# PSUM bank placement and semaphore waits in the routing and expert-unit phases, and the width of the convolution-tap copy

A Trainium2 kernel in raw Bass, reviewed for correctness before it was run.

## The reference

~~~python
import math
import jax, jax.numpy as jnp
from jax import lax
import numpy as np
D_MODEL = 1024
BATCH = 1
SEQ = 256
DEPTH = 1
D_CONV = D_MODEL
CONV_WIDTH = 31
N_HEADS = 8
HEAD_DIM = 64
V_DIM = 2 * HEAD_DIM
ROT_DIM = HEAD_DIM // 4
ROPE_THETA = 500000.0
Q_BLOCK = 128
QK_W = N_HEADS * 2 * HEAD_DIM
V_W = N_HEADS * V_DIM
N_EXPERTS = 32
TOP_K = 4
D_FF = D_MODEL
SWIGLU_ALPHA = 1.702
SWIGLU_LIMIT = 7.0
EPS = 1e-6
IN_COLS = 2 * D_CONV + 2 * QK_W + V_W + 2 * D_MODEL
kernel_name = 'hybrid_conformer_diffattn_moe_block'
def rms_norm(x, g):
    xf = x.astype(jnp.float32)
    y = xf * lax.rsqrt(jnp.mean(xf * xf, axis=-1, keepdims=True) + EPS)
    return (y * g.astype(jnp.float32)).astype(x.dtype)
def layer_norm(x, g, b):
    xf = x.astype(jnp.float32)
    mu = jnp.mean(xf, axis=-1, keepdims=True)
    var = jnp.mean(jnp.square(xf - mu), axis=-1, keepdims=True)
    y = (xf - mu) * lax.rsqrt(var + EPS)
    return (y * g.astype(jnp.float32) + b.astype(jnp.float32)).astype(x.dtype)
def rope_tables(positions):
    inv = ROPE_THETA ** (-jnp.arange(0, ROT_DIM, 2, dtype=jnp.float32) / ROT_DIM)
    ang = positions.astype(jnp.float32)[..., None] * inv
    return jnp.cos(ang)[:, :, None, None, :], jnp.sin(ang)[:, :, None, None, :]
def partial_rope(t, cos, sin):
    rot, rest = t[..., :ROT_DIM], t[..., ROT_DIM:]
    x1, x2 = rot[..., :ROT_DIM // 2], rot[..., ROT_DIM // 2:]
    rot = jnp.concatenate([x1 * cos - x2 * sin, x2 * cos + x1 * sin], axis=-1)
    return jnp.concatenate([rot.astype(t.dtype), rest], axis=-1)
def conformer_conv(u_glu, conv_w, conv_b, ln_g, ln_b, w_out, b_out):
    a, gt = jnp.split(u_glu, 2, axis=-1)
    u = a * jax.nn.sigmoid(gt)
    u = lax.conv_general_dilated(
        u, conv_w[:, None, :], window_strides=(1,),
        padding=[(CONV_WIDTH - 1, 0)],
        dimension_numbers=('NWC', 'WIO', 'NWC'),
        feature_group_count=D_CONV) + conv_b
    u = jax.nn.silu(layer_norm(u, ln_g, ln_b))
    return u @ w_out + b_out
def diff_attention(q, k, v, lam, lam_init, subln_g):
    B, S = q.shape[0], q.shape[1]
    nb = S // Q_BLOCK
    scale = HEAD_DIM ** -0.5
    qb = q.reshape(B, nb, Q_BLOCK, N_HEADS, 2, HEAD_DIM).transpose(1, 0, 2, 3, 4, 5)
    k_pos = jnp.arange(S)
    def block(args):
        qi, i = args
        s = jnp.einsum('bqhcd,bkhcd->bhcqk', qi, k,
                       preferred_element_type=jnp.float32) * scale
        q_pos = i * Q_BLOCK + jnp.arange(Q_BLOCK)
        causal = k_pos[None, :] <= q_pos[:, None]
        p = jax.nn.softmax(jnp.where(causal, s, -jnp.inf), axis=-1)
        a = p[:, :, 0] - lam * p[:, :, 1]
        return jnp.einsum('bhqk,bkhe->bqhe', a.astype(v.dtype), v)
    o = lax.map(block, (qb, jnp.arange(nb)))
    o = o.transpose(1, 0, 2, 3, 4).reshape(B, S, N_HEADS, V_DIM)
    o = rms_norm(o, subln_g) * (1.0 - lam_init)
    return o.reshape(B, S, V_W)
def mixer(h, cos, sin, w_in, conv_w, conv_b, conv_ln_g, conv_ln_b, w_conv_out, b_conv_out,
          q_norm_g, k_norm_g, lambda_q1, lambda_k1, lambda_q2, lambda_k2, lam_init,
          subln_g, w_attn_out, b_gate, w_o):
    B, S = h.shape[0], h.shape[1]
    u = h @ w_in
    c0 = 2 * D_CONV
    u_conv, q, k, v, g = jnp.split(
        u, [c0, c0 + QK_W, c0 + 2 * QK_W, c0 + 2 * QK_W + V_W], axis=-1)
    y_conv = conformer_conv(u_conv, conv_w, conv_b, conv_ln_g, conv_ln_b, w_conv_out, b_conv_out)
    q = partial_rope(rms_norm(q.reshape(B, S, N_HEADS, 2, HEAD_DIM), q_norm_g), cos, sin)
    k = partial_rope(rms_norm(k.reshape(B, S, N_HEADS, 2, HEAD_DIM), k_norm_g), cos, sin)
    v = v.reshape(B, S, N_HEADS, V_DIM)
    lam = (jnp.exp(jnp.sum(lambda_q1 * lambda_k1).astype(jnp.float32))
           - jnp.exp(jnp.sum(lambda_q2 * lambda_k2).astype(jnp.float32)) + lam_init)
    y_attn = diff_attention(q, k, v, lam, lam_init, subln_g) @ w_attn_out
    g_conv, g_attn = jnp.split(jax.nn.sigmoid(g + b_gate), 2, axis=-1)
    return (g_conv * y_conv + g_attn * y_attn) @ w_o
def moe(h, w_router, b_router, w_up, b_up, w_down, b_down):
    B, S, D = h.shape
    t = h.reshape(B * S, D)
    logits = (t @ w_router + b_router).astype(jnp.float32)
    top_vals, top_idx = lax.top_k(logits, TOP_K)
    wts = jax.nn.softmax(top_vals, axis=-1)
    combine = jnp.sum(jax.nn.one_hot(top_idx, N_EXPERTS, dtype=jnp.float32) * wts[..., None],
                      axis=1).astype(t.dtype)
    y = jnp.zeros_like(t)
    for e in range(N_EXPERTS):
        gu = t @ w_up[e] + b_up[e]
        glu = jnp.minimum(gu[:, 0::2], SWIGLU_LIMIT)
        lin = jnp.clip(gu[:, 1::2], -SWIGLU_LIMIT, SWIGLU_LIMIT)
        act = glu * jax.nn.sigmoid(SWIGLU_ALPHA * glu) * (lin + 1.0)
        y = y + combine[:, e:e + 1] * (act @ w_down[e] + b_down[e])
    return y.reshape(B, S, D)
def setup_inputs(seed: int = 0) -> dict:
    key = jax.random.key(seed)
    ks = jax.random.split(key, 32)
    f32 = jnp.float32
    L = DEPTH
    def nrm(k, shape, scale):
        return jax.random.normal(k, shape, f32) * scale
    return {
        'x': nrm(ks[0], (BATCH, SEQ, D_MODEL), 1.0),
        'c': nrm(ks[1], (BATCH, D_MODEL), 1.0),
        'positions': (jnp.arange(SEQ, dtype=jnp.int32)[None, :]
                      + jax.random.randint(ks[2], (BATCH, 1), 0, 1024, dtype=jnp.int32)),
        'w_ada': nrm(ks[3], (L, D_MODEL, 6 * D_MODEL), 0.5 * D_MODEL ** -0.5),
        'b_ada': nrm(ks[4], (L, 6 * D_MODEL), 0.02),
        'norm1_g': 1.0 + nrm(ks[5], (L, D_MODEL), 0.1),
        'w_in': nrm(ks[6], (L, D_MODEL, IN_COLS), D_MODEL ** -0.5),
        'conv_w': nrm(ks[7], (L, CONV_WIDTH, D_CONV), CONV_WIDTH ** -0.5),
        'conv_b': nrm(ks[8], (L, D_CONV), 0.02),
        'conv_ln_g': 1.0 + nrm(ks[9], (L, D_CONV), 0.1),
        'conv_ln_b': nrm(ks[10], (L, D_CONV), 0.02),
        'w_conv_out': nrm(ks[11], (L, D_CONV, D_MODEL), D_CONV ** -0.5),
        'b_conv_out': nrm(ks[12], (L, D_MODEL), 0.02),
        'q_norm_g': 1.0 + nrm(ks[13], (L, HEAD_DIM), 0.1),
        'k_norm_g': 1.0 + nrm(ks[14], (L, HEAD_DIM), 0.1),
        'lambda_q1': nrm(ks[15], (L, HEAD_DIM), 0.1),
        'lambda_k1': nrm(ks[16], (L, HEAD_DIM), 0.1),
        'lambda_q2': nrm(ks[17], (L, HEAD_DIM), 0.1),
        'lambda_k2': nrm(ks[18], (L, HEAD_DIM), 0.1),
        'subln_g': 1.0 + nrm(ks[19], (L, V_DIM), 0.1),
        'w_attn_out': nrm(ks[20], (L, V_W, D_MODEL), V_W ** -0.5),
        'b_gate': nrm(ks[21], (L, 2 * D_MODEL), 0.02),
        'w_o': nrm(ks[22], (L, D_MODEL, D_MODEL), D_MODEL ** -0.5),
        'norm2_g': 1.0 + nrm(ks[23], (L, D_MODEL), 0.1),
        'w_router': nrm(ks[24], (L, D_MODEL, N_EXPERTS), D_MODEL ** -0.5),
        'b_router': nrm(ks[25], (L, N_EXPERTS), 0.01),
        'w_up': nrm(ks[26], (L, N_EXPERTS, D_MODEL, 2 * D_FF), D_MODEL ** -0.5),
        'b_up': nrm(ks[27], (L, N_EXPERTS, 2 * D_FF), 0.02),
        'w_down': nrm(ks[28], (L, N_EXPERTS, D_FF, D_MODEL), D_FF ** -0.5),
        'b_down': nrm(ks[29], (L, N_EXPERTS, D_MODEL), 0.02),
    }
def reference(x, c, positions, w_ada, b_ada, norm1_g, w_in, conv_w, conv_b, conv_ln_g, conv_ln_b,
              w_conv_out, b_conv_out, q_norm_g, k_norm_g, lambda_q1, lambda_k1, lambda_q2, lambda_k2,
              subln_g, w_attn_out, b_gate, w_o, norm2_g, w_router, b_router, w_up, b_up, w_down, b_down):
    cos, sin = rope_tables(positions)
    c_act = jax.nn.silu(c)
    for l in range(DEPTH):
        lam_init = 0.8 - 0.6 * math.exp(-0.3 * l)
        mod = (c_act @ w_ada[l] + b_ada[l])[:, None, :]
        shift1, scale1, gate1, shift2, scale2, gate2 = jnp.split(mod, 6, axis=-1)
        h = rms_norm(x, norm1_g[l]) * (1.0 + scale1) + shift1
        x = x + gate1 * mixer(h, cos, sin, w_in[l], conv_w[l], conv_b[l], conv_ln_g[l], conv_ln_b[l],
                              w_conv_out[l], b_conv_out[l], q_norm_g[l], k_norm_g[l],
                              lambda_q1[l], lambda_k1[l], lambda_q2[l], lambda_k2[l], lam_init,
                              subln_g[l], w_attn_out[l], b_gate[l], w_o[l])
        h = rms_norm(x, norm2_g[l]) * (1.0 + scale2) + shift2
        x = x + gate2 * moe(h, w_router[l], b_router[l], w_up[l], b_up[l], w_down[l], b_down[l])
    return x
_drawn_inputs = setup_inputs
def setup_inputs(seed=0):
    import zlib
    import numpy as np
    out = dict(_drawn_inputs(seed))
    spreads = {}
    factors = {'conv_b': 6.231,
     'conv_ln_g': 3.539,
     'conv_ln_b': 8.0,
     'b_conv_out': 6.887,
     'q_norm_g': 4.637,
     'k_norm_g': 5.349,
     'lambda_q1': 6.327,
     'lambda_k1': 8.0,
     'lambda_q2': 6.476,
     'lambda_k2': 8.0,
     'subln_g': 2.964,
     'b_gate': 8.0,
     'b_router': 4.571,
     'b_up': 8.0,
     'b_down': 8.0}
    for name, (base, spread) in spreads.items():
        noise = np.random.default_rng([zlib.crc32(name.encode()), seed]).standard_normal(out[name].shape)
        drawn = base * np.exp(spread * noise) if base else spread * noise
        out[name] = __import__('jax').numpy.asarray(drawn.astype(out[name].dtype))
    for name, factor in factors.items():
        out[name] = (out[name] * factor).astype(out[name].dtype)
    return out
~~~

## The kernel before

This version read memory that it had not written, or went out of bounds:

~~~text
RuntimeError: Attempt to read data for psum tensor bank2 (id: 3) accessed memory that's partially uninitialized
~~~

Parts that the change does not touch are left out, as marked.

~~~python
import math
from contextlib import ExitStack
import concourse.bass as bass
from concourse import mybir
F32 = mybir.dt.float32
BF16 = mybir.dt.bfloat16
I32 = mybir.dt.int32
U32 = mybir.dt.uint32
ALU = mybir.AluOpType
ACT = mybir.ActivationFunctionType
AX = mybir.AxisListType.X
P = 128
T = 256
TT = T // P
D = 1024
KD = D // P
NB = 512
HEADS = 8
HD = 64
VD = 128
ROT = 16
HALF = ROT // 2
THETA = 500000.0
TAPS = 31
PAD = TAPS - 1
EXPERTS = 32
TOPK = 4
SLOTS = 32
UCOLS = 64
GROUPS = P // SLOTS
CHUNKS = 6
EPS = 1e-6
PARTS = 5
MEAN_AT, VAR_AT = 2, 4
ALPHA = 1.702
LIMIT = 7.0
LAM_INIT = 0.2
SUBLN = 1.0 - LAM_INIT
BLOCKF = KD * NB
RING = 6
NSLOT = 11
GATE_SLOT, VALUE_SLOT, HEAD_SLOT, CONV_SLOT, SMALL_SLOT = 6, 7, 8, 9, 10
SLOT_ORDER = (0, VALUE_SLOT, 1, HEAD_SLOT, 2, 3, CONV_SLOT, GATE_SLOT, 4, 5, SMALL_SLOT)
MASKED = -1e30
ROUTED = 4096.0
TWO_PI = 6.283185307179586
TWO_PI_HI = 6.28125
TWO_PI_MID = 0.0019350051879882812
TWO_PI_LO = 3.0199159819567e-07
ROUND = 12582912.0
PI_F = 3.1415925
def build(nc, x, c, positions, w_ada, b_ada, norm1_g, w_in, conv_w, conv_b, conv_ln_g, conv_ln_b,
# ... lines 53 to 55 left out
    with ctx:
        def sb(name, shape, dt=F32):
            return ctx.enter_context(nc.sbuf_tensor(name, shape, dt))
        def sem(name):
            return ctx.enter_context(nc.semaphore(name))
        W = sb("weights", [P, NSLOT * BLOCKF])
# ... lines 62 to 113 left out
        actT = area_q[:, 768:1024].rearrange("p (r s) -> p r s", r=2)
        xg = area_q[:, 1024:1280]
        combT = area_q[0:EXPERTS, 512:512 + T]
        rankT = area_q[0:EXPERTS, 768:768 + T // 2].bitcast(BF16)
# ... lines 118 to 121 left out
        pick = area_k[:, 0:TT * SLOTS].rearrange("p (t s) -> p t s", t=TT)
        pickw = area_k[:, 64:64 + TT * P].rearrange("p (t s) -> p t s", t=TT)
        junk = area_k[:, 64:64 + NB]
        lgT_sb = area_k[:, 64:64 + T]
# ... lines 126 to 149 left out
        maskb = small([P, 3 * P], BF16)
        ones = small([P, P])
        ones_b = small([P, P], BF16)
        wr = small([P, KD, EXPERTS])
        wr_sum = small([P, EXPERTS])
        b2 = small([P, EXPERTS])
        esum = small([P, EXPERTS])
        mod2 = small([P, 2, KD])
        thr = small([EXPERTS, T // SLOTS])
        above = small([EXPERTS, T // SLOTS])
        pos0 = small([P, TT])
        h_ss = small([P, 2, TT])
        h_bias = small([P, TT])
        upper = small([P, TT, T], BF16)
        cT = small([P, KD])
        c_sig = small([P, KD])
        c_act = small([P, KD, 32])
        convw = small([P, 2, P])
        cols = small([P, 48])
        mod1 = small([P, 2, KD])
        lam = small([P, 8])
        pos_i = small([P, TT], I32)
        pos_f = small([P, TT])
        inv_f = small([P, HALF])
        eps = small([P, 1])
        ssq = small([P, 16])
        rstd = small([P, 16])
        qk_ss = small([P, 2, 8])
        aT = small([P, 384])
        smax = small([P, 2, 4])
# ... lines 180 to 195 left out
        PS = [ctx.enter_context(nc.psum_tensor(f"bank{i}", [P, NB], F32)) for i in range(8)]
        UP, GX, DOWN, TR = PS[0], PS[1], PS[2], PS[3]
        Y = [[PS[4], PS[5]], [PS[6], PS[7]]]
# ... lines 199 to 216 left out
        conv_done, csq_ready, ln_ready, sw_sig, swish_ready = (
            sem(n) for n in ("conv_done", "csq_ready", "ln_ready", "sw_sig", "swish_ready"))
        gate_ready, mixed, h_sq, h_rms, ws_ready, b2_done, pos0_ready = (
            sem(n) for n in ("gate_ready", "mixed", "h_sq", "h_rms", "ws_ready", "b2_done", "pos0_ready"))
        lg_ready, tw_ready, routed_ready, comb_ready, m_ready, oh_ready, units_ready = (
            sem(n) for n in ("lg_ready", "tw_ready", "routed_ready", "comb_ready", "m_ready",
# ... lines 223 to 229 left out
        UP_DONE, DOWN_DONE = chunk_used[3], chunk_used[5]
# ... lines 231 to 255 left out
        SHIFT = (RING - len(blocks)) % RING
# ... lines 257 to 294 left out
        CONV_USE = use_of["conv", 0]
        QK_USE = use_of["qk", 0]
        V_USE = use_of["v", 0]
        QKT_USE = use_of["qkT", 0]
        ADA_USE = [use_of["ada", 0], use_of["ada", 1]]
        YC_USE = [use_of["y_conv", i] for i in range(4)]
        OT_USE = use_of["oT", 0]
        YA_USE = use_of["y_attn", 0]
        MT_USE = use_of["mixT", 0]
        WO_USE = use_of["w_o", 0]
        M2T_USE = [use_of["mod2T", i] for i in range(2)]
        X1T_USE = [use_of["x1T", i] for i in range(4)]
        LGT_USE, LG_USE, RK_USE, GA_USE, END_USE, CT_USE, UN_USE = (
            use_of[n, 0] for n in ("lgT", "logits", "rank", "gather", "ends", "combT", "units"))
        assert GA_USE % 4 == 1
        MEAN_USE, VAR_USE = use_of["mean", 0], use_of["var", 0]
# ... lines 311 to 335 left out
        def freed(eng, use):
            eng.wait_ge(bank_free[use % 4], use // 4 + 1)
        def fill(pe, use):
            if use >= 4:
                pe.wait_ge(bank_free[use % 4], use // 4)
        block = ctx.enter_context(nc.Block())
        @block.sync
        def _(sp):
            sp.dma_start(cT[:], c.rearrange("b (p k) -> p (b k)", k=KD)).then_inc(in_c, 16)
            for n, src in enumerate(blocks):
# ... lines 346 to 353 left out
                for half in range(parts_of(n)):
                    pair = parts_of(n) == 2
                    sp.dma_start(dst[:, :, T * half:T * half + T] if pair else dst,
                                 src[:, :, half, :] if pair else src).then_inc(blk_full[place(n)], 16)
            def load_chunk(e, j):
                if j < 4:
# ... lines 360 to 370 left out
            load_chunk(0, 2)
            sp.wait_ge(ebias_ready, 3 * PARTS)
            load_chunk(0, 3)
            for i in range(2):
# ... lines 375 to 477 left out
        MADE = 1 + 1 + 1 + 1 + 2 + 1 + 2 * TT + 1 + 3 + 2 + (1 + 2) + (1 + 3) + 1 + 1 + HALF + 1
        @block.scalar
        def _(act_e):
# ... lines 481 to 534 left out
            for i in range(8):
# ... lines 536 to 540 left out
                s.activation(qk_ss[:, 1, :], qk_ss[:, 0, :], ACT.Sqrt, scale=1.0 / HD, bias=eps[:]).then_inc(glu_sig, 1)
            act_e.wait_ge(bias_step, PARTS)
            for i in range(4):
                full(act_e, V_USE + i)
                s.copy(v_tok[:, i % 2, NB * (i // 2):NB * (i // 2) + NB], bank(V_USE + i)[:, :]).then_inc(
                    bank_free[(V_USE + i) % 4], 1)
            for i in range(8):
                full(act_e, QKT_USE + i)
                dst = (qT if i < 4 else kT)[:, 2 * (i % 4):2 * (i % 4) + 2, :]
                s.copy(dst, bank(QKT_USE + i)[:, :].rearrange("p (h t) -> p h t", h=2)).then_inc(
                    bank_free[(QKT_USE + i) % 4], 1)
            def keep_aT(h):
                use = aT_use(h)
                full(act_e, use)
                s.copy(aT[:], bank(use)[:, 0:384]).then_inc(bank_free[use % 4], 1)
            def attended(h):
                use = o_use(h)
# ... lines 558 to 561 left out
            for h in range(HEADS):
                par = h % 2
                act_e.wait_ge(s_max, h + 1)
                for part in range(2):
                    sc = PS[4 + 2 * par + part]
                    for blk_q, (a, b) in enumerate(((0, P), (P, 3 * P))):
                        at = 2 * blk_q + part
                        s.activation(pr[:, par, part, a:b], sc[:, a:b], ACT.Exp, scale=HD ** -0.5,
                                     bias=smax[:, par, at:at + 1], accum_out=ssum[:, par, at:at + 1]).then_inc(exp_done, 1)
                if h:
                    keep_aT(h - 1)
                use = gate_use(h)
                full(act_e, use)
                s.copy(gates[:, h % 2, NB * (h // 2):NB * (h // 2) + NB], bank(use)[:, :]).then_inc(bank_free[use % 4], 1)
                if h:
                    attended(h - 1)
# ... lines 578 to 594 left out
                s.activation(gates[:, tt, :], gates[:, tt, :], ACT.Sigmoid).then_inc(gate_ready, 1)
            for i in range(4):
                full(act_e, OT_USE + i)
                s.activation(oT[:, 4 * (i % 2):4 * (i % 2) + 4, P * (i // 2):P * (i // 2) + P],
                             bank(OT_USE + i)[:, :].rearrange("p (k t) -> p k t", k=4), ACT.Copy,
                             scale=cols[:, 25:26]).then_inc(bank_free[(OT_USE + i) % 4], 1)
            for i in range(4):
                full(act_e, MT_USE + i)
                s.copy(mixT[:, 4 * (i % 2):4 * (i % 2) + 4, P * (i // 2):P * (i // 2) + P],
                       bank(MT_USE + i)[:, :].rearrange("p (k t) -> p k t", k=4)).then_inc(bank_free[(MT_USE + i) % 4], 1)
            def square(tt, half):
                freed(act_e, WO_USE + 2 * tt + half)
                s.activation(junk, x_tok[:, tt, NB * half:NB * half + NB], ACT.Square,
                             accum_out=h_ss[:, half, tt:tt + 1]).then_inc(h_sq, 1)
            def keep_x1T(i):
                tt, half = i // 2, i % 2
                full(act_e, X1T_USE[i])
                s.copy(x1T[:, 4 * half:4 * half + 4, P * tt:P * tt + P],
                       bank(X1T_USE[i])[:, :].rearrange("p (k t) -> p k t", k=4)).then_inc(bank_free[X1T_USE[i] % 4], 1)
            for i in range(3):
                square(i // 2, i % 2)
            for i in range(3):
                keep_x1T(i)
            square(1, 1)
            act_e.wait_ge(h_rms, 1)
            act_e.wait_ge(h_sq, 4)
            for tt in range(TT):
                s.activation(rstd2[:, tt:tt + 1], h_ss[:, 1, tt:tt + 1], ACT.Sqrt, scale=1.0 / D,
                             bias=h_bias[:, tt:tt + 1]).then_inc(h_rms, 1)
            full(act_e, LGT_USE)
            s.copy(lgT_sb, bank(LGT_USE)[:, 0:T]).then_inc(bank_free[LGT_USE % 4], 1)
            act_e.wait_ge(lg_ready, 1)
            s.activation(tw[:], topf[:], ACT.Exp).then_inc(tw_ready, 1)
            act_e.wait_ge(gathered, 1)
            s.copy(xg, GX[:, 0:T]).then_inc(xs_ready, 1)
            full(act_e, CT_USE)
            s.copy(combT, bank(CT_USE)[0:EXPERTS, 0:T]).then_inc(bank_free[CT_USE % 4], 1)
            act_e.wait_ge(units_ready, 2)
            count = act_e.value_load(unit_ends[0:1, EXPERTS - 1:EXPERTS], min_val=EXPERTS, max_val=UCOLS - 1)
            with act_e.Fori(0, count) as u:
                act_e.wait_ge(glu_ready, u + 1)
                s.activation(sg, glu, ACT.Sigmoid, scale=ALPHA).then_inc(sg_ready, 1)
                act_e.wait_ge(gathered, u + 2)
                s.copy(xg, GX[:, 0:T]).then_inc(xs_ready, 1)
                act_e.wait_ge(t_done, u + 1)
                s.copy(actT, TR[:, 0:T].rearrange("p (r s) -> p r s", r=2)).then_inc(actT_ready, 1)
                act_e.wait_ge(xt_done, u + 2)
                s.copy(Cmb, GX[:, 0:T]).then_inc(cmb_ready, 1)
            for tt in range(TT):
                act_e.wait_ge(combined, 2 * tt + 2)
                s.copy(x_tok[:, tt, NB:D], Y[tt][1][:, :]).then_inc(out_right, 1)
        @block.vector
        def _(dve):
            v = nc.vector
            n = 0
            def step(ins):
                nonlocal n
                n += 1
                ins.then_inc(dve_step, 1)
                dve.wait_ge(dve_step, n)
            step(v.memset(eps[:], EPS))
            step(v.memset(bias_f, 0.0))
            step(v.memset(ada_bias[:, 0, :], 0.0))
            v.memset(col_rows, 0.0).then_inc(zeroed, 1)
            dve.wait_ge(act_step, 1)
            v.tensor_tensor(c_act[:], c_sig[:].unsqueeze(2).to_broadcast([P, KD, 32]),
                            cT[:].unsqueeze(2).to_broadcast([P, KD, 32]), ALU.mult).then_inc(c_ready, 1)
            dve.wait_ge(x_ssq, TT + 1)
            step(v.reciprocal(rstd[:, 0:TT], rstd[:, 0:TT]))
            for tt in range(TT):
                v.tensor_scalar(h1[:, tt, :], x_tok[:, tt, :], rstd[:, tt:tt + 1], None, ALU.mult).then_inc(xn_ready, 1)
            full(dve, CWT_USE)
            v.tensor_copy(convw[:, :, :], bank(CWT_USE)[:, 0:2 * P].rearrange("p (a c) -> p a c", a=2)).then_inc(
                bank_free[CWT_USE % 4], 1)
            full(dve, CLT_USE)
            step(v.tensor_copy(cols[:], bank(CLT_USE)[:, 0:48]))
            v.tensor_scalar(cols[:, 25:26], cols[:, 24:25], SUBLN, None, ALU.mult).then_inc(bank_free[CLT_USE % 4], 1)
            dve.wait_ge(in_rows, 16)
            full(dve, M1_USE)
            v.tensor_tensor(modrow, bank(M1_USE)[:, :], ada_bias[:, 0, :], ALU.add).then_inc(bank_free[M1_USE % 4], 1)
            full(dve, MT1_USE)
            mod1T = bank(MT1_USE)[:, :].rearrange("p (j i r) -> p i j r", j=4, i=4)
            halves = mod1[:, :, :].rearrange("p s (i j) -> p s i j", i=2)
            step(v.tensor_copy(halves[:, 0, :, :], mod1T[:, 0:2, :, 0]))
            v.scalar_tensor_tensor(halves[:, 1, :, :], mod1T[:, 2:4, :, 0], 1.0,
# ... lines 680 to 686 left out
            def ada_row(gi):
                use = ADA_USE[gi]
                dve.wait_ge(in_rows2, 64)
                full(dve, use)
                v.tensor_tensor(modrow2[:, gi, :], bank(use)[:, :], ada_bias[:, 1 + gi, :], ALU.add).then_inc(bank_free[use % 4], 1)
            def glu_tile(k):
                use = CONV_USE + k
                dve.wait_ge(glu_sig, k + 1)
                v.tensor_tensor(u_conv[:, k, PAD:PAD + T], bank(use)[:, 0:T], sg_conv[:, k % 2, :],
                                ALU.mult).then_inc(bank_free[use % 4], 1)
            def tap(k, w):
                at = KD * w + k
                return convw[:, at // P, at % P:at % P + 1]
            def conv(pair, w0, w1):
                nonlocal n
                tiles = (2 * pair, 2 * pair + 1)
                if w0 == 0:
                    for k in tiles:
                        dve.wait_ge(bank_free[(CONV_USE + k) % 4], (CONV_USE + k) // 4 + 1)
                for w in range(w0, w1):
                    for k in tiles:
                        acc = conv_acc[:, k, :]
                        if w == 0:
                            ins = v.tensor_scalar(acc, u_conv[:, k, 0:T], tap(k, 0), cols[:, k:k + 1], ALU.mult, ALU.add)
                        else:
                            dve.wait_ge(dve_step, n if w == w0 or (w == TAPS - 1 and k == tiles[1]) else n - 1)
                            ins = v.scalar_tensor_tensor(acc, u_conv[:, k, w:w + T], tap(k, w), acc,
                                                         ALU.mult, ALU.add)
                        if w < TAPS - 1:
                            n += 1
                            ins.then_inc(dve_step, 1)
# ... lines 718 to 752 left out
            step(v.tensor_scalar(lam[:, 5:6], lam[:, 4:5], -LAM_INIT, None, ALU.add))
            conv(0, 16, TAPS)
            glu_tile(3)
            glu_tile(4)
# ... lines 757 to 867 left out
            step(v.tensor_tensor(shifted, wr[:], mod2[:, 0, :].unsqueeze(2).to_broadcast([P, KD, EXPERTS]), ALU.mult))
            step(v.tensor_reduce(wr_sum[:], shifted.rearrange("p k e -> p e k"), axis=AX, op=ALU.add))
            v.tensor_tensor(wr_sum[0:1, :], wr_sum[0:1, :], br_b[0:1, :], ALU.add).then_inc(ws_ready, 1)
            v.tensor_tensor(wr[:], wr[:], mod2[:, 1, :].unsqueeze(2).to_broadcast([P, KD, EXPERTS]), ALU.mult).then_inc(ws_ready, 1)
            dve.wait_ge(gate_ready, TT)
# ... lines 873 to 884 left out
            dve.wait_ge(mod_ready, 16 * 12)
            def add_branch(tt, half):
                use = WO_USE + 2 * tt + half
                cs = slice(NB * half, NB * half + NB)
                full(dve, use)
                step(v.tensor_tensor(bank(use)[:, :], bank(use)[:, :], gate1[:, cs], ALU.mult))
                v.tensor_tensor(x_tok[:, tt, cs], x_tok[:, tt, cs], bank(use)[:, :], ALU.add).then_inc(bank_free[use % 4], 1)
            for i in range(3):
                add_branch(i // 2, i % 2)
            dve.wait_ge(h_sq, 3)
            v.tensor_scalar(h_bias[:], h_ss[:, 0, :], 1.0 / D, EPS, ALU.mult, ALU.add).then_inc(h_rms, 1)
            step(v.tensor_copy(area_k[:, 2128:2128 + KD], mod2[:, 1, :]))
            step(v.tensor_copy(area_k[:, 2128 + KD:2128 + 2 * KD], mod2[:, 0, :]))
            add_branch(1, 1)
            full(dve, X1T_USE[3])
            v.tensor_copy(x1T[:, 4:8, P:2 * P], bank(X1T_USE[3])[:, :].rearrange("p (k t) -> p k t", k=4)).then_inc(
                bank_free[X1T_USE[3] % 4], 1)
            dve.wait_ge(h_rms, 1 + TT)
            step(v.reciprocal(rstd2, rstd2))
            step(v.tensor_copy(place_s, iota_s))
            dve.wait_ge(b2_done, 1)
            step(v.tensor_copy(b2[:], bank(LG_USE)[:, 2 * EXPERTS:3 * EXPERTS]))
            full(dve, LG_USE)
            for tt in range(TT):
                ins = v.scalar_tensor_tensor(lg[:, tt, :], bank(LG_USE)[:, EXPERTS * tt:EXPERTS * tt + EXPERTS], rstd2[:, tt:tt + 1],
                                             b2[:], ALU.mult, ALU.add)
            ins.then_inc(bank_free[LG_USE % 4], 1)
            freed(dve, LG_USE)
            for tt in range(TT):
                ins = v.max(top[:, tt, :], lg[:, tt, :])
            step(ins)
            for tt in range(TT):
                ins = v.max_index(topi[:, tt, :], top[:, tt, :], lg[:, tt, :])
            step(ins)
# ... lines 919 to 924 left out
            v.tensor_tensor(topf[:].rearrange("p (t k) -> p t k", t=TT), top[:, :, 0:TOPK],
                            top[:, :, 0:1].to_broadcast([P, TT, TOPK]), ALU.subtract).then_inc(lg_ready, 1)
            full(dve, RK_USE)
            v.tensor_scalar(pos0[:], bank(RK_USE)[:, T + 4:T + 4 + TT], -ROUTED, None, ALU.add).then_inc(pos0_ready, 1)
            step(v.tensor_copy(ecol[0:EXPERTS, 0:1], bank(RK_USE)[0:EXPERTS, T:T + 1]))
            dve.wait_ge(pos0_ready, 1)
            for tt in range(TT):
# ... lines 932 to 937 left out
            v.tensor_copy(m_col[:, 0:1], ecol[e, 1:2]).then_inc(m_ready, 1)
            v.tensor_scalar(rankT, bank(RK_USE)[0:EXPERTS, 0:T], -ROUTED, None, ALU.add).then_inc(bank_free[RK_USE % 4], 1)
            dve.wait_ge(tw_ready, 1)
            by_tile = tw[:].rearrange("p (t k) -> p t k", t=TT)
# ... lines 942 to 957 left out
            v.tensor_tensor(ubase, u_end[e, :], onehot[e, :], ALU.mult).then_inc(oh_ready, 1)
            def apply_mod(link, at, done):
                seen = GX[:, T:2 * T].rearrange("p (r g s) -> p r g s", r=2, g=GROUPS)
                to = xgT.rearrange("p r (g s) -> p r g s", g=GROUPS)
                link(v.tensor_tensor(to, seen, xg_scale.unsqueeze(3).to_broadcast([P, 2, GROUPS, SLOTS]), ALU.mult), at)
                v.tensor_tensor(to, to, xg_shift.unsqueeze(3).to_broadcast([P, 2, GROUPS, SLOTS]), ALU.add).then_inc(done, 1)
            dve.wait_ge(xt_done, 1)
            apply_mod(lambda ins, at: step(ins), 0, xm_ready)
            full(dve, UN_USE)
            b = bank(UN_USE)
            v.tensor_copy(upos, b[:, 0:TT * UCOLS].rearrange("p (t u) -> p t u", t=TT)).then_inc(units_ready, 1)
            v.tensor_copy(uwt, b[:, 128:128 + TT * UCOLS].rearrange("p (t u) -> p t u", t=TT)).then_inc(units_ready, 1)
            dve.wait_ge(units_ready, 2)
            v.memset(Cmb, 0.0).then_inc(cmb_ready, 1)
            v.memset(oe, 0.0).then_inc(oe_ready, 1)
            dve.wait_ge(ebias_ready, 3 * PARTS)
            def make_pick(u):
                for tt in range(TT):
                    ins = v.tensor_scalar(pick[:, tt, :], place_s[:, 0, :], upos[:, tt, bass.ds(u, 1)], rstd2[:, tt:tt + 1],
                                          ALU.is_equal, ALU.mult)
                ins.then_inc(pick_ready, 1)
            def make_sel(u):
                v.tensor_copy(sel, onehot[:, bass.ds(u, 1)].to_broadcast([3 * EXPERTS, SLOTS])).then_inc(sel_ready, 1)
            count = dve.value_load(unit_ends[0:1, EXPERTS - 1:EXPERTS], min_val=EXPERTS, max_val=UCOLS - 1)
            PER_UNIT = 3
            with dve.Fori(0, count) as u:
                def link(ins, k):
                    ins.then_inc(u_step, 1)
                    dve.wait_ge(u_step, u * PER_UNIT + k)
                dve.wait_ge(xt_done, u + 1)
                for tt in range(TT):
                    ins = v.tensor_scalar(pickw[:, tt, :], place_s.rearrange("p a s -> p (a s)"),
                                          upos[:, tt, bass.ds(u, 1)], uwt[:, tt, bass.ds(u, 1)],
                                          ALU.is_equal, ALU.mult)
                ins.then_inc(pickw_ready, 1)
                make_pick(u + 1)
                dve.wait_ge(UP_DONE, u + 1)
# ... lines 995 to 1002 left out
                make_sel(u + 1)
                dve.wait_ge(xt_done, u + 2)
                apply_mod(link, 3, xm_ready)
                dve.wait_ge(DOWN_DONE, u + 1)
# ... lines 1007 to 1011 left out
        def _(pe):
# ... lines 1013 to 1026 left out
            pe.wait_ge(in_cols, 16 * 9)
            rest = TAPS * KD - P
            t.transpose(bank(CWT_USE)[:, 0:P], convw_rows[:, 0, :], ident[:])
            t.transpose(bank(CWT_USE)[:, P:P + rest], convw_rows[0:rest, 1, :], ident[0:rest, 0:rest]).then_inc(bank_full[CWT_USE % 4], 1)
            t.transpose(bank(CLT_USE)[:, 0:40], col_rows[:, :], ident[0:40, 0:40])
            for r in range(2):
# ... lines 1033 to 1111 left out
            def attend(h):
# ... lines 1113 to 1119 left out
                t.matmul(o[:, VD:2 * VD], aT[:, P:2 * P], vh[:, 0, :], start=True, stop=False)
                t.matmul(o[:, VD:2 * VD], aT[:, 2 * P:3 * P], vh[:, 1, :], start=False, stop=True).then_inc(
                    bank_full[use % 4], 1)
            pe.wait_ge(bias_step, PARTS)
            for h in range(HEADS):
                par = h % 2
# ... lines 1126 to 1148 left out
                if h == MEAN_AT:
                    fill(pe, MEAN_USE)
                    pe.wait_ge(conv_sum, 1)
                    t.matmul(bank(MEAN_USE)[:, 0:T], ones[:], ln_std[:], start=True, stop=True).then_inc(
                        bank_full[MEAN_USE % 4], 1)
                if h == VAR_AT:
                    fill(pe, VAR_USE)
                    pe.wait_ge(conv_sum, 2)
                    t.matmul(bank(VAR_USE)[:, 0:T], ones[:], ln_std[:], start=True, stop=True).then_inc(
                        bank_full[VAR_USE % 4], 1)
            turn(HEADS - 1)
# ... lines 1160 to 1168 left out
            for i in range(4):
                use = OT_USE + i
                fill(pe, use)
                for k in range(4):
                    kk = 4 * (i % 2) + k
                    ins = t.transpose(bank(use)[:, P * k:P * k + P], o_tok[:, i // 2, P * kk:P * kk + P], ident[:])
                ins.then_inc(bank_full[use % 4], 1)
            conv_out(3)
# ... lines 1177 to 1182 left out
            for i in range(4):
                use = MT_USE + i
                pe.wait_ge(mixed, 3 + i // 2)
                fill(pe, use)
                for k in range(4):
                    kk = 4 * (i % 2) + k
                    ins = t.transpose(bank(use)[:, P * k:P * k + P], gates[:, i // 2, P * kk:P * kk + P], ident[:])
                ins.then_inc(bank_full[use % 4], 1)
            wait_block(WO0)
            wait_block(WO0 + 1)
            for i in range(4):
                use = WO_USE + i
                fill(pe, use)
                tt, n = i // 2, WO0 + i % 2
                if n == WO0:
# ... lines 1198 to 1203 left out
            def turn_x1(i):
                use, tt, half = X1T_USE[i], i // 2, i % 2
                fill(pe, use)
                for j in range(4):
                    kk, r = 2 * half + j // 2, j % 2
                    ins = t.transpose(bank(use)[:, P * j:P * j + P],
                                      x_tok[:, tt, T * kk:T * kk + T].rearrange("p (c r) -> p r c", r=2)[:, r, :], ident[:])
                ins.then_inc(bank_full[use % 4], 1)
            def seed(tt, i):
                t.matmul(Y[tt][i][:, :], ident[:], x_tok[:, tt, NB * i:NB * i + NB], start=True, stop=True, skip_group_check=True)
            for i in range(4):
                turn_x1(i)
            seed(0, 0)
            fill(pe, LGT_USE)
            for i in range(4):
                freed(pe, X1T_USE[i])
            pe.wait_ge(ws_ready, 2)
            for r in range(2):
                for g in range(GROUPS):
                    ins = t.matmul(bank(LGT_USE)[EXPERTS * g:EXPERTS * g + EXPERTS, 0:T], wr[:, 2 * g + r, :], x1T[:, 2 * g + r, :],
                                   start=(r == 0), stop=(r == 1))
            ins.then_inc(bank_full[LGT_USE % 4], 1)
            fill(pe, LG_USE)
            t.matmul(bank(LG_USE)[:, 2 * EXPERTS:3 * EXPERTS], ones[:], wr_sum[:], start=True, stop=True).then_inc(b2_done, 1)
            freed(pe, LGT_USE)
            for tt in range(TT):
                ins = t.matmul(bank(LG_USE)[:, EXPERTS * tt:EXPERTS * tt + EXPERTS], lgT_sb[:, P * tt:P * tt + P], esum[:],
                               start=True, stop=True)
            ins.then_inc(bank_full[LG_USE % 4], 1)
            seed(0, 1)
            seed(1, 0)
            seed(1, 1)
            pe.wait_ge(routed_ready, 1)
            fill(pe, RK_USE)
            b = bank(RK_USE)
            for j in range(TT):
                for tt in range(j + 1):
                    t.matmul(b[:, T + 4 + j:T + 5 + j], upper[:, tt, P * j:P * j + P], routed[:, tt, 0:1], start=(tt == 0), stop=(tt == j))
            for tt in range(TT):
                t.matmul(b[0:EXPERTS, T:T + 1], routed[:, tt, :], ones_b[:, 0:1], start=(tt == 0), stop=(tt == TT - 1))
            for tt in range(TT):
                ins = t.matmul(b[0:EXPERTS, 0:T], routed[:, tt, :], upper[:, tt, :], start=(tt == 0), stop=(tt == TT - 1))
            ins.then_inc(bank_full[RK_USE % 4], 1)
            def gather():
                for tt in range(TT):
                    for g in range(GROUPS):
                        ins = t.matmul(GX[SLOTS * g:SLOTS * g + SLOTS, 0:T], pick[:, tt, :], x_tok[:, tt, T * g:T * g + T],
                                       start=(tt == 0), stop=(tt == TT - 1))
                ins.then_inc(gathered, 1)
            def transpose_halves(bank_, at, src):
                for r in range(2):
                    ins = t.transpose(bank_[:, at + P * r:at + P * r + P], src.rearrange("p (c r) -> p r c", r=2)[:, r, :], ident[:])
                return ins
            def combine(done=None):
                for tt in range(TT):
                    for i in range(2):
                        rows = slice(P // 2 * i, P // 2 * i + P // 2)
                        ins = t.matmul(Y[tt][i][:, :], Cmb[rows, P * tt:P * tt + P], oe[rows, :], start=False, stop=True,
                                       skip_group_check=True)
                        if done is not None:
                            ins.then_inc(done, 1)
            def bias_rows(bank_, groups, col):
                for n_, g in enumerate(groups):
                    t.matmul(bank_[SLOTS * g:SLOTS * g + SLOTS, :], sel, ebias[:, col + NB * n_:col + NB * n_ + NB],
                             start=True, stop=False)
            e = slice(0, EXPERTS)
            fill(pe, GA_USE)
            pe.wait_ge(pick_ready, 1)
            gather()
            pe.wait_ge(m_ready, 1)
            fill(pe, END_USE)
            for i in range(2):
                t.matmul(bank(END_USE)[0:3 * EXPERTS, i:i + 1], tri[:, i, :, :].rearrange("p a b -> p (a b)"), m_col[:, 0:1],
                         start=True, stop=True)
            t.matmul(bank(END_USE)[0:1, 32:32 + EXPERTS], m_col[:, 0:1], tri[:, 0, 0, :],
                     start=True, stop=True).then_inc(bank_full[END_USE % 4], 1)
            pe.wait_ge(xs_ready, 1)
            transpose_halves(GX, T, xg).then_inc(xt_done, 1)
            pe.wait_ge(comb_ready, 1)
            fill(pe, CT_USE)
            for tt in range(TT):
                ins = t.transpose(bank(CT_USE)[0:EXPERTS, P * tt:P * tt + P], comb[:, tt, :], ident[:])
            ins.then_inc(bank_full[CT_USE % 4], 1)
            pe.wait_ge(oh_ready, 2)
            fill(pe, UN_USE)
            b = bank(UN_USE)
            t.matmul(b[:, 0:TT * UCOLS].rearrange("p (t u) -> p t u", t=TT), ones_b[0:EXPERTS, :],
                     ubase.unsqueeze(1).to_broadcast([EXPERTS, TT, UCOLS]), start=True, stop=False)
            for tt in range(TT):
                t.matmul(b[:, UCOLS * tt:UCOLS * tt + UCOLS], rankT[:, P * tt:P * tt + P], onehot_b[e, :], start=False,
                         stop=(tt == TT - 1))
            freed(pe, CT_USE)
            for tt in range(TT):
                ins = t.matmul(b[:, P + UCOLS * tt:P + UCOLS * tt + UCOLS], combT[:, P * tt:P * tt + P], onehot[e, :],
                               start=True, stop=True)
            ins.then_inc(bank_full[UN_USE % 4], 1)
            pe.wait_ge(units_ready, 2)
            def unit(e, u):
                pe.wait_ge(xm_ready, u + 1)
                pe.wait_ge(sel_ready, u + 1)
                bias_rows(UP, range(GROUPS), 0)
                for j in range(4):
                    w = up_chunk(e, j)
                    pe.wait_ge(w_full[chunk_slot(e, j)], chunk_landed(e, j))
                    for r in range(2):
                        for g in range(GROUPS):
                            ins = t.matmul(UP[SLOTS * g:SLOTS * g + SLOTS, :], xgT[:, r, SLOTS * j:SLOTS * j + SLOTS],
                                           w[:, r, NB * g:NB * g + NB], start=False, stop=(j == 3 and r == 1))
                    ins.then_inc(chunk_used[j], 1)
                pe.wait_ge(oe_ready, u + 1)
                pe.wait_ge(cmb_ready, u + 1)
                combine()
                bias_rows(DOWN, (0, 2), 2 * D)
                pe.wait_ge(pick_ready, u + 2)
                gather()
                pe.wait_ge(act_ready, u + 1)
                transpose_halves(TR, 0, act).then_inc(t_done, 1)
                pe.wait_ge(xs_ready, u + 2)
                transpose_halves(GX, T, xg)
                pe.wait_ge(pickw_ready, u + 1)
                for tt in range(TT):
                    ins = t.transpose(GX[:, P * tt:P * tt + P], pickw[:, tt, :], ident[:])
                ins.then_inc(xt_done, 1)
                pe.wait_ge(actT_ready, u + 1)
                for h in range(2):
                    w = down_chunk(e, h)
                    pe.wait_ge(w_full[chunk_slot(e, 4 + h)], chunk_landed(e, 4 + h))
                    for g in range(2):
                        at = SLOTS * (2 * h + g)
                        for i in range(2):
                            for r in range(2):
                                rows = slice(SLOTS * (2 * i + r), SLOTS * (2 * i + r) + SLOTS)
                                ins = t.matmul(DOWN[rows, :], actT[:, r, at:at + SLOTS], w[:, g, r, NB * i:NB * i + NB],
                                               start=(r == 1 and h == 0 and g == 0), stop=(h == 1 and g == 1))
                    ins.then_inc(chunk_used[4 + h], 1)
# ... lines 1339 to 1344 left out
            pe.wait_ge(xm_ready, begin + 1)
            pe.wait_ge(cmb_ready, begin + 1)
            pe.wait_ge(oe_ready, begin + 1)
            combine(combined)
_INS = ['x', 'c', 'positions', 'w_ada', 'b_ada', 'norm1_g', 'w_in', 'conv_w', 'conv_b', 'conv_ln_g', 'conv_ln_b',
        'w_conv_out', 'b_conv_out', 'q_norm_g', 'k_norm_g', 'lambda_q1', 'lambda_k1', 'lambda_q2', 'lambda_k2',
        'subln_g', 'w_attn_out', 'b_gate', 'w_o', 'norm2_g', 'w_router', 'b_router', 'w_up', 'b_up', 'w_down', 'b_down']
def kernel(**inputs):
# ... lines 1353 to 1357 left out
    for name in _INS:
        a = _np.ascontiguousarray(inputs[name])
        arrays[f"in_{name}"] = a
        args.append(nc.dram_tensor(f"in_{name}", a.shape, mybir.dt.from_np(a.dtype), kind="ExternalInput").ap())
    args.append(nc.dram_tensor("out_0", (1, T, D), F32, kind="ExternalOutput").ap())
    build(nc, *args)
    r = _run(nc, [arrays], core_ids=[0])
    return r.results[0]["out_0"]
~~~

## The change

The tap copy is cut to the 248 columns that the two transposes fill, so it no longer reads the unwritten end of its bank. The router-bias product moves from the logits bank to the rank bank, and the combine-weight transposes move from `GX` to the free half of `TR`. One engine then no longer reads a bank while another works in it. The sum-of-squares passes over `junk` are chained by `h_sq`, and the wait for the expert biases moves to the tensor engine, which is the engine that reads them.

~~~diff
--- before.py
+++ after.py
@@ -163,9 +163,9 @@
         upper = small([P, TT, T], BF16)
         cT = small([P, KD])
         c_sig = small([P, KD])
         c_act = small([P, KD, 32])
-        convw = small([P, 2, P])
+        convw = small([P, KD * TAPS])
         cols = small([P, 48])
         mod1 = small([P, 2, KD])
         lam = small([P, 8])
         pos_i = small([P, TT], I32)
@@ -603,8 +603,10 @@
                 s.copy(mixT[:, 4 * (i % 2):4 * (i % 2) + 4, P * (i // 2):P * (i // 2) + P],
                        bank(MT_USE + i)[:, :].rearrange("p (k t) -> p k t", k=4)).then_inc(bank_free[(MT_USE + i) % 4], 1)
             def square(tt, half):
                 freed(act_e, WO_USE + 2 * tt + half)
+                if tt or half:
+                    act_e.wait_ge(h_sq, 2 * tt + half)
                 s.activation(junk, x_tok[:, tt, NB * half:NB * half + NB], ACT.Square,
                              accum_out=h_ss[:, half, tt:tt + 1]).then_inc(h_sq, 1)
             def keep_x1T(i):
                 tt, half = i // 2, i % 2
@@ -637,10 +639,9 @@
                 act_e.wait_ge(gathered, u + 2)
                 s.copy(xg, GX[:, 0:T]).then_inc(xs_ready, 1)
                 act_e.wait_ge(t_done, u + 1)
                 s.copy(actT, TR[:, 0:T].rearrange("p (r s) -> p r s", r=2)).then_inc(actT_ready, 1)
-                act_e.wait_ge(xt_done, u + 2)
-                s.copy(Cmb, GX[:, 0:T]).then_inc(cmb_ready, 1)
+                s.copy(Cmb, TR[:, T:2 * T]).then_inc(cmb_ready, 1)
             for tt in range(TT):
                 act_e.wait_ge(combined, 2 * tt + 2)
                 s.copy(x_tok[:, tt, NB:D], Y[tt][1][:, :]).then_inc(out_right, 1)
         @block.vector
@@ -663,9 +664,9 @@
             step(v.reciprocal(rstd[:, 0:TT], rstd[:, 0:TT]))
             for tt in range(TT):
                 v.tensor_scalar(h1[:, tt, :], x_tok[:, tt, :], rstd[:, tt:tt + 1], None, ALU.mult).then_inc(xn_ready, 1)
             full(dve, CWT_USE)
-            v.tensor_copy(convw[:, :, :], bank(CWT_USE)[:, 0:2 * P].rearrange("p (a c) -> p a c", a=2)).then_inc(
+            v.tensor_copy(convw[:], bank(CWT_USE)[:, 0:KD * TAPS]).then_inc(
                 bank_free[CWT_USE % 4], 1)
             full(dve, CLT_USE)
             step(v.tensor_copy(cols[:], bank(CLT_USE)[:, 0:48]))
             v.tensor_scalar(cols[:, 25:26], cols[:, 24:25], SUBLN, None, ALU.mult).then_inc(bank_free[CLT_USE % 4], 1)
@@ -695,9 +696,9 @@
                 v.tensor_tensor(u_conv[:, k, PAD:PAD + T], bank(use)[:, 0:T], sg_conv[:, k % 2, :],
                                 ALU.mult).then_inc(bank_free[use % 4], 1)
             def tap(k, w):
                 at = KD * w + k
-                return convw[:, at // P, at % P:at % P + 1]
+                return convw[:, at:at + 1]
             def conv(pair, w0, w1):
                 nonlocal n
                 tiles = (2 * pair, 2 * pair + 1)
                 if w0 == 0:
@@ -902,9 +903,9 @@
             dve.wait_ge(h_rms, 1 + TT)
             step(v.reciprocal(rstd2, rstd2))
             step(v.tensor_copy(place_s, iota_s))
             dve.wait_ge(b2_done, 1)
-            step(v.tensor_copy(b2[:], bank(LG_USE)[:, 2 * EXPERTS:3 * EXPERTS]))
+            step(v.tensor_copy(b2[:], bank(RK_USE)[:, T + EXPERTS:T + 2 * EXPERTS]))
             full(dve, LG_USE)
             for tt in range(TT):
                 ins = v.scalar_tensor_tensor(lg[:, tt, :], bank(LG_USE)[:, EXPERTS * tt:EXPERTS * tt + EXPERTS], rstd2[:, tt:tt + 1],
                                              b2[:], ALU.mult, ALU.add)
@@ -969,9 +970,8 @@
             v.tensor_copy(uwt, b[:, 128:128 + TT * UCOLS].rearrange("p (t u) -> p t u", t=TT)).then_inc(units_ready, 1)
             dve.wait_ge(units_ready, 2)
             v.memset(Cmb, 0.0).then_inc(cmb_ready, 1)
             v.memset(oe, 0.0).then_inc(oe_ready, 1)
-            dve.wait_ge(ebias_ready, 3 * PARTS)
             def make_pick(u):
                 for tt in range(TT):
                     ins = v.tensor_scalar(pick[:, tt, :], place_s[:, 0, :], upos[:, tt, bass.ds(u, 1)], rstd2[:, tt:tt + 1],
                                           ALU.is_equal, ALU.mult)
@@ -1222,10 +1222,11 @@
                 for g in range(GROUPS):
                     ins = t.matmul(bank(LGT_USE)[EXPERTS * g:EXPERTS * g + EXPERTS, 0:T], wr[:, 2 * g + r, :], x1T[:, 2 * g + r, :],
                                    start=(r == 0), stop=(r == 1))
             ins.then_inc(bank_full[LGT_USE % 4], 1)
+            fill(pe, RK_USE)
+            t.matmul(bank(RK_USE)[:, T + EXPERTS:T + 2 * EXPERTS], ones[:], wr_sum[:], start=True, stop=True).then_inc(b2_done, 1)
             fill(pe, LG_USE)
-            t.matmul(bank(LG_USE)[:, 2 * EXPERTS:3 * EXPERTS], ones[:], wr_sum[:], start=True, stop=True).then_inc(b2_done, 1)
             freed(pe, LGT_USE)
             for tt in range(TT):
                 ins = t.matmul(bank(LG_USE)[:, EXPERTS * tt:EXPERTS * tt + EXPERTS], lgT_sb[:, P * tt:P * tt + P], esum[:],
                                start=True, stop=True)
@@ -1233,9 +1234,8 @@
             seed(0, 1)
             seed(1, 0)
             seed(1, 1)
             pe.wait_ge(routed_ready, 1)
-            fill(pe, RK_USE)
             b = bank(RK_USE)
             for j in range(TT):
                 for tt in range(j + 1):
                     t.matmul(b[:, T + 4 + j:T + 5 + j], upper[:, tt, P * j:P * j + P], routed[:, tt, 0:1], start=(tt == 0), stop=(tt == j))
@@ -1296,8 +1296,9 @@
             for tt in range(TT):
                 ins = t.matmul(b[:, P + UCOLS * tt:P + UCOLS * tt + UCOLS], combT[:, P * tt:P * tt + P], onehot[e, :],
                                start=True, stop=True)
             ins.then_inc(bank_full[UN_USE % 4], 1)
+            pe.wait_ge(ebias_ready, 3 * PARTS)
             pe.wait_ge(units_ready, 2)
             def unit(e, u):
                 pe.wait_ge(xm_ready, u + 1)
                 pe.wait_ge(sel_ready, u + 1)
@@ -1315,16 +1316,15 @@
                 combine()
                 bias_rows(DOWN, (0, 2), 2 * D)
                 pe.wait_ge(pick_ready, u + 2)
                 gather()
+                pe.wait_ge(pickw_ready, u + 1)
+                for tt in range(TT):
+                    t.transpose(TR[:, T + P * tt:T + P * tt + P], pickw[:, tt, :], ident[:])
                 pe.wait_ge(act_ready, u + 1)
                 transpose_halves(TR, 0, act).then_inc(t_done, 1)
                 pe.wait_ge(xs_ready, u + 2)
-                transpose_halves(GX, T, xg)
-                pe.wait_ge(pickw_ready, u + 1)
-                for tt in range(TT):
-                    ins = t.transpose(GX[:, P * tt:P * tt + P], pickw[:, tt, :], ident[:])
-                ins.then_inc(xt_done, 1)
+                transpose_halves(GX, T, xg).then_inc(xt_done, 1)
                 pe.wait_ge(actT_ready, u + 1)
                 for h in range(2):
                     w = down_chunk(e, h)
                     pe.wait_ge(w_full[chunk_slot(e, 4 + h)], chunk_landed(e, 4 + h))
~~~

## The check

The check is the build for the chip, then a run in the instruction-level simulator with its race detector on. The run must end, and the outputs must be finite and agree with the reference within bounds. The ways it can end:

A. it passes
B. a data race: two accesses to the same memory (SBUF, PSUM or DRAM) that nothing orders, a PSUM bank conflict among them
C. a semaphore race: a wait that different increments can meet, or an increment or clear that is not ordered with a wait and can change what the wait sees
D. deadlock or hang: instructions wait on each other for ever, whether the build finds the cycle, the simulator stops, or the run times out
E. NaN or inf turns up in an output or on the way
F. wrong values: finite, but they differ from the reference by more than the check allows
G. a read of memory that was never written or still holds another tile's data, or an access out of bounds
H. the build refuses the kernel: no space, an operand or instruction that the hardware rules do not allow, or a check of the builder such as low-precision accumulation
I. the chip stops the program with an error

## The review, before the run

**Tap copy.** `rest = TAPS * KD - P` is 120, so the transposes fill columns 0:248 of the bank. The old copy read 256 columns. The new one reads `0:KD * TAPS`, which is 248. `tap` now uses the flat index `KD * w + k`, at most 247, and the two transposed pieces are adjacent, so the mapping is unchanged. The reported bank2 must be the bank of `CWT_USE`. The use table is not shown, but no other edited read covers unwritten columns.

**Squares.** `square` for i = 2·tt+half waits for `h_sq` ≥ i. Only the squares increment it, in that order, so the waits are 1, 2, 3. The wait for 4 before `rstd2` also covers the overwrite of `junk` by `lgT_sb`.

**Router bias.** `GA_USE % 4 == 1`; if the routing uses are numbered consecutively, RK is bank 0 and LG is bank 3.
- The product goes to columns 288:320 of RK. Later RK groups use 0:256, 256 and 260:262.
- `fill(pe, RK_USE)` needs the use four earlier, `X1T_USE[2]`, which PE has already waited for.
- The vector engine reads after `b2_done` while PE writes LG in another bank.
- PE returns to RK only after `routed_ready`, which comes later in vector order than the stepped `b2` copy.
- `bank_full` and `bank_free` for RK still get one increment each. A later `start=True` clears written-bits and not data (the Trainium skill, "PSUM — Partial Sum Buffer").

**`TR`.** In unit u PE transposes `pickw` into 256:512 and then `act` into 0:256, which carries `t_done`.
- PE completes matmuls in program order (the Trainium skill, "TensorE: Matmul & The Clock Gate"), so `t_done` ≥ u+1 covers both halves for ScalarE.
- The next write to `TR` follows `pe.wait_ge(cmb_ready, u + 1)`. One memset plus one copy per unit makes that exactly the previous copy.
- The first use follows `freed(pe, CT_USE)`.
- `Cmb` is overwritten only after `t_done`, which follows `combine()` in PE order.

**`GX`.** ScalarE reads the left half before `xs_ready`. PE then fills the right half, and the vector engine reads it after `xt_done`. The next gather follows `xm_ready`. ScalarE no longer reads `GX` beside `apply_mod`.

**`pick` and `pickw`.** The vector engine rewrites them after `xt_done` ≥ u+1. The `pickw` transposes and the gather precede that increment in PE order, so it still protects both.

**Waits against increments.** `gathered`, `xs_ready`, `xt_done` and `pick_ready` start at 1 and gain one per unit, matching the u+2 waits. `pickw_ready` and `t_done` match u+1. PE now waits for `pickw_ready` before `act_ready`. The vector engine raises it before its wait on `UP_DONE`, so no cycle forms.

**`ebias`.** `bias_rows` on PE is the reader, and PE now waits for 15 directly. The vector engine can reach `pick` and `pickw` earlier than before. Those `area_k` bytes were already being written before its old wait, so no new overlap appears.

**Numerics.** The layout of `Cmb` and the arithmetic are unchanged. `TR` columns end at 512, and shapes agree.

**Least trust.** `make_sel(u + 1)` stands before `dve.wait_ge(xt_done, u + 2)`, while `bias_rows(DOWN, ...)` of unit u still reads `sel`. `UP_DONE` alone does not cover that read. A wait on `gathered` or `t_done` in the omitted lines just above would close it, but none is visible. The old run stopped at an uninitialised read that was probably early, so that run gives little evidence about later races. The attention phase is also mostly out of sight.

Every changed line closes, and the remaining risk lies in omitted code.

A 0.52, B 0.20, C 0.03, D 0.05, E 0.02, F 0.06, G 0.08, H 0.03, I 0.01

Forecast: A

## The result

The version passed the check.

## Why

**Tap copy.** `rest = TAPS * KD - P` is 248 − 128 = 120, so the two transposes write columns 0:128 and 128:248. The old copy took `bank(CWT_USE)[:, 0:2 * P]`, which is 256 columns, so eight had no write among the lines printed. The new copy takes `0:KD * TAPS`, exactly 248. `tap` indexes `convw[:, at:at + 1]` with `at` at most 8·30 + 7 = 247, and the old split index named the same columns. A copy wider than 248 columns would again take in columns that no printed line writes.

The old error names bank2. The use table is left out, so that bank2 is the bank of `CWT_USE` is an inference. The pass agrees with it.

**Router bias.** The product now goes to RK columns 288:320 and signals `b2_done`. PE then goes on to the logits, which lie in another bank. RK is written again only after `pe.wait_ge(routed_ready, 1)`. Routing is chosen from `lg`, which needs `b2`, so the stepped copy of `b2` is done by then. In the old place, `b2_done` let the vector engine read LG columns 64:96 while PE could already be writing columns 0:64 of that bank. The old run stopped at its read error and shows nothing of this.

**`TR`.** In each unit PE writes `TR[:, T + P * tt:...]` first and the `act` transposes second, and the last of these raises `t_done`. One wait, `act_e.wait_ge(t_done, u + 1)`, therefore covers both copies. Had the `pickw` transposes stood after `t_done`, ScalarE could have copied `Cmb` before they were done.

The next write to `TR` follows `pe.wait_ge(cmb_ready, u + 1)`. The memset gives one increment and each unit one more, so in unit u that value needs the copy of unit u−1. `Cmb` itself is rewritten only after `t_done`, and `combine()` comes before that signal in PE order.

**`GX`.** ScalarE copies the left half and raises `xs_ready`. Only then does PE fill the right half and raise `xt_done`, on which `apply_mod` waits. Before the change, ScalarE copied `Cmb` out of `GX` on the same signal that let the vector engine read `GX`. That overlap is gone.

**`junk`.** `square` waits for `h_sq` of 1, 2 and 3 before its second, third and fourth write, and only the squares raise that semaphore. Without these waits no printed semaphore orders the first three writes to `junk` against each other. The fourth was already ordered: `freed` makes it wait for `add_branch(1, 1)`, which follows `dve.wait_ge(h_sq, 3)`.

**`ebias`.** `bias_rows` on PE reads it, and PE now has `pe.wait_ge(ebias_ready, 3 * PARTS)` before the first unit. The old wait stood on the vector engine after the first `xm_ready` increment, and no line printed ties PE's first `bias_rows(UP, ...)` to it.

**What stays open.** The edits came together, so no run shows which of them were needed besides some cure for the read error. The pass covers `sel` as well, but the line that keeps `make_sel(u + 1)` behind `bias_rows(DOWN, (0, 2), 2 * D)` is not among those printed.

## On a chip

Not run on a chip. The Trainium skill, "PSUM — Partial Sum Buffer", says that two engines in one bank and 32-partition quadrant at once raise an error even when both only read. The printed waits keep the changed uses of `GX`, `TR` and the RK bank apart, but nothing shown settles that for the omitted phases at chip timing.

## The review in hindsight

The forecast was right. The step that decided it was comparing written extents with read extents: 120 + 128 = 248 columns against a copy of 256, then checking that `tap` never passes 247. That found the likely cause of the old error and showed that the edit removes it without a new layout fault.

The second deciding step was the order inside one unit. The review placed the `pickw` transposes, the `act` transposes with `t_done`, and the `cmb_ready` wait in PE order, and counted the memset as the first increment. That closed the moved `Cmb` copy.

The doubt about `make_sel(u + 1)` was fair on the printed lines. The review named the waits that would close it and did not turn a missing line into a fault. The run found no race there, though it does not show which line orders it.

One gap is small: `routed_ready` was put later "in vector order", yet its increment is not printed. The dependence of routing on `lg`, and of `lg` on `b2`, was the stronger argument.

## What to carry to other kernels

When a copy leaves a PSUM bank, add up the columns that the producing instructions write and make the copy no wider than that; a rounded-up width reads columns that those instructions did not write. When a producer is moved to another bank or half, check three things again: the signal comes after the last moved write, the next write waits for the last reader, and the counts allow for any increment made before the loop. When a wait moves between engines, find the engine that reads the data and see that it now holds the wait, or waits for a signal that another engine raises after passing that wait.
